# Multi-layer transformer with mixed attention chains and a 32-expert mixture

A Trainium2 kernel in Tile, and a series of changes to it. Each change is traced through the code, then its result is given.

Matrix products run on the tensor engine into two tags of four PSUM banks each, `"b"` and `"g"`, and the vector and scalar engines evacuate them. Expert weights, but for one tile of expert 1 (`spare`), are loaded by `nc.sync` into slots of [128, 4096] F32 in three pools, `ring` (3 slots), `ring2` (4) and `ring3` (1), chosen by `pick`, outside the dynamic loop from a running tile count. `pairs_of` unrolls the 32 experts in pairs; `gather` selects up to 64 tokens for each, and `expert` adds the results, but for those of the last expert, into `facc`. Between experts 19 and 20 a dynamic loop handles tokens beyond the capacity `CAP`, reading the expert number from `ti`. The scheduler derives the semaphore waits between conflicting accesses and the slot waits from the order in which the code accesses each tile.

## The inputs

The reference program's inputs, by name, type and shape:

~~~text
x: float32 [1, 256, 1024]
ln_in_g: float32 [1024]
ln_in_b: float32 [1024]
w_in: float32 [1, 1024, 5120]
b_gate: float32 [1, 2048]
lambda_q1: float32 [1, 64]
lambda_k1: float32 [1, 64]
lambda_q2: float32 [1, 64]
lambda_k2: float32 [1, 64]
subln_w: float32 [1, 128]
rel_bias: float32 [1, 8, 257]
w_branch_a: float32 [1, 512, 1024]
w_branch_b: float32 [1, 512, 1024]
w_out: float32 [1, 1024, 1024]
ln1_g: float32 [1, 1024]
ln1_b: float32 [1, 1024]
w_router: float32 [1, 1024, 32]
b_router: float32 [1, 32]
w_exp_in: float32 [1, 32, 1024, 2048]
b_exp_in: float32 [1, 32, 2048]
w_exp_out: float32 [1, 32, 1024, 1024]
b_exp_out: float32 [1, 32, 1024]
ln2_g: float32 [1, 1024]
ln2_b: float32 [1, 1024]
c_2: float32 [1, 1024]
ada_w_2: float32 [2, 1024, 6144]
ada_b_2: float32 [2, 6144]
norm_mix_2: float32 [2, 1024]
norm_mlp_2: float32 [2, 1024]
w_in_ab_2: float32 [1, 1024, 3584]
conv_w_2: float32 [1, 3, 512]
hg_norm_2: float32 [1, 512]
lb_logits_2: float32 [3, 512]
w_out_ab_2: float32 [1, 1024, 1024]
w_qkv_2: float32 [1, 1024, 3072]
q_norm_2: float32 [1, 64]
k_norm_2: float32 [1, 64]
w_out_c_2: float32 [1, 1024, 1024]
mlp_w1_2: float32 [2, 1024, 4096]
mlp_w2_2: float32 [2, 4096, 1024]
~~~

## The kernel

This version passes the check below. Parts that the changes do not touch are left out, as marked.

~~~python
import math
from contextlib import ExitStack
import concourse.bass as bass
import concourse.tile as tile
from concourse import mybir
from concourse.bass import ds
from concourse._compat import with_exitstack
F32 = mybir.dt.float32
F32R = mybir.dt.float32r
I32 = mybir.dt.int32
U32 = mybir.dt.uint32
AF = mybir.ActivationFunctionType
ALU = mybir.AluOpType
AX = mybir.AxisListType
ET = mybir.EngineType
NE = 32
CAP = 64
ALPHA = 2.0 ** 0.25
LAM_INIT = 0.8 - 0.6 * math.exp(0.0)
NEG = -1.0e30
class Fill:
    def __init__(self):
        self.q = []
        self.rate = 1.0
        self.due = 0.0
    def add(self, g):
        self.q.append(g)
    def tick(self):
        self.due += self.rate
        while self.due >= 1.0:
            self.due -= 1.0
            self.one()
# ... lines 33 to 40 left out
    def drain(self):
        while self.one():
            pass
        self.due = 0.0
class Spare:
    def __init__(self, first, second):
        self.first, self.second = first, second
# ... lines 48 to 60 left out
):
    nc = tc.nc
    V, S, G, T = nc.vector, nc.scalar, nc.gpsimd, nc.tensor
    PSUM = bass.MemoryType.PSUM
    const = ctx.enter_context(tc.tile_pool(name="const", bufs=1))
    act = ctx.enter_context(tc.tile_pool(name="act", bufs=1))
    ring = ctx.enter_context(tc.tile_pool(name="ring", bufs=3))
    wsp = ctx.enter_context(tc.tile_pool(name="wsp", bufs=2))
    t2 = ctx.enter_context(tc.tile_pool(name="t2", bufs=8))
    accp = ctx.enter_context(tc.tile_pool(name="accp", bufs=5))
    sm = ctx.enter_context(tc.tile_pool(name="sm", bufs=10))
    pp = ctx.enter_context(tc.tile_pool(name="pp", bufs=4, space=PSUM))
    dram = ctx.enter_context(tc.tile_pool(name="dram", bufs=1, space=bass.MemoryType.DRAM))
    def bank(name="bank", tag="b"):
        return pp.tile([128, 512], F32, tag=tag, name=name)
    def tmp(name, n=512, dt=F32):
        return t2.tile([128, 512], dt, tag="t", name=name)[:, :n]
    def small(name, n=32):
        return sm.tile([128, 64], F32, tag="m", name=name)[:, :n]
    def bc_rows(src, n):
        return bass.AP(tensor=src.tensor, offset=src.offset, ap=[[0, 128], [1, n]])
    def rows_of(src, n, w=128):
        return bass.AP(tensor=src.tensor, offset=src.offset, ap=[[w, n], [1, w]])
# ... lines 84 to 87 left out
    x_tm = act.tile([128, 2, 1024], F32, name="x_tm")
    h1 = act.tile([128, 2, 1024], F32, name="h1")
    bcs = act.tile([128, 2, 1024], F32, name="bcs")
# ... lines 91 to 94 left out
    ident = const.tile([128, 128], F32, name="ident")
# ... lines 96 to 98 left out
    def wload(src, shape_str, pool=None, parts=1, pin=False, **kw):
        s = (pool or ring).tile([128, 4096], F32, tag="w", name="w")
        n = 1
        for d in src.shape[1:]:
            n *= d
        view = s[:, 0:n].rearrange(shape_str, **kw)
        k = src.shape[1] // parts
        for i in range(parts):
            ins = nc.sync.dma_start(view[:, i * k:(i + 1) * k], src[:, i * k:(i + 1) * k])
            mark["SP"] = ins.ins
            if pin:
                keep(ins)
        return view
    def wcols(w, c0, ncol, k0=0, kc=8, pool=None, parts=1, pin=False):
        return wload(w[k0 * 128:(k0 + kc) * 128, c0:c0 + ncol].rearrange("(k p) n -> p k n", p=128),
                     "p (k n) -> p k n", k=kc, pool=pool, parts=parts, pin=pin)
# ... lines 115 to 119 left out
    raw1, raw2, rb = [accp.tile([128, 512], F32, tag="a", name=n) for n in ("raw1", "raw2", "rb")]
# ... lines 121 to 135 left out
    zero = const.tile([128, 1], F32, name="zero")
    V.memset(zero, 0.0)
    mhalf = const.tile([128, 1], F32, name="mhalf")
# ... lines 139 to 149 left out
    def rsqrt_g(dst, src, eps, scale=1.0):
        n = dst.shape[1]
        v = small("rsq_v", n)
        V.tensor_scalar(v, src, scale, eps, op0=ALU.mult, op1=ALU.add)
        mark["G"] = G.tensor_tensor(dst, v, mhalf.to_broadcast([128, n]), op=ALU.pow).ins
    def stats(src, t, mv, name):
        st = small(name + "st", 12).rearrange("p (a k) -> p a k", a=2)
        for a in range(2):
            V.bn_stats(st[:, a, :], src[:, a * 512:(a + 1) * 512])
        return V.bn_aggr(mv[:, t, :], st).ins
    def split(hi, lo, src):
        mark["S"] = S.copy(hi, src).ins
        mark["V"] = V.tensor_tensor(lo, src, hi.bitcast(F32), op=ALU.subtract).ins
        return mark["V"]
    def two(a, c):
        return a[:, c:c + 2, :].rearrange("p a t -> p (a t)")
# ... lines 166 to 176 left out
        def f(c, p):
            v = tmp("aff") if keep is None else two(keep, c)
            S.activation(v[:, 0:256], p[:, 0:256], AF.Identity, bias=b[:, c:c + 1], scale=g[:, c:c + 1])
            V.tensor_scalar(v[:, 256:512], p[:, 256:512], g[:, c + 1:c + 2], b[:, c + 1:c + 2],
                            op0=ALU.mult, op1=ALU.add)
            if xh is not None:
                return split(two(xh, c), two(xl, c), v)
        return f
    hold, ready, deferred = [], [], []
    def wsplit(ws, k, n0):
        if ready:
            return ready.pop(0)
        wh = wsp.tile([128, 2, 512], F32R, tag="wh", name="wh")
        wl = wsp.tile([128, 2, 512], F32R, tag="wl", name="wl")
# ... lines 191 to 214 left out
    def gemm_b(xh, xl, ws, n0, outs):
# ... lines 216 to 228 left out
        return last.ins
    def whole(ws, n0=0, ks=range(8)):
        return [(ws, k, n0, k) for k in ks]
    def gemm_wide(ah, al, tiles, outs, side=iter(()), done=lambda n, t: None, cut=False):
# ... lines 233 to 240 left out
    def pieces(n, t, split=True):
        return [slice(0, 256), slice(256, 512)] if split and n == 1 and t == 1 else [slice(0, 512)]
# ... lines 243 to 262 left out
    def banks(name):
        return [bank(name, "g") for _ in range(2)]
    st1 = ExitStack()
    st2 = ExitStack()
    ring2 = st2.enter_context(tc.tile_pool(name="ring2", bufs=4, reuse_waits="tile"))
    ring3 = st2.enter_context(tc.tile_pool(name="ring3", bufs=1, reuse_waits="tile"))
    p1 = st1.enter_context(tc.tile_pool(name="p1", bufs=1))
    bias_b0 = p1.tile([128, 5, 256], F32, name="bias")
    xhl = ring2.tile([128, 2, 8, 256], F32R, tag="w", name="xhl")
    ohl = ring2.tile([128, 2, 2, 4, 256], F32R, tag="w", name="ohl")
    qk = ring2.tile([128, 4096], F32, tag="w", name="qk")
    vab = ring2.tile([128, 4096], F32, tag="w", name="vab")
    wa_t1 = ring3.tile([128, 2, 4, 512], F32, tag="w", name="wa")
# ... lines 276 to 278 left out
    def bias_b(h):
        return bias_b0[:, h] if h < 5 else bias_b1[:, h - 5]
# ... lines 281 to 292 left out
    vT0 = const.tile([128, 16], F32, name="vT0")
# ... lines 294 to 299 left out
    def spread(*srcs, eng=nc.sync):
        for i, v in enumerate(srcs):
            n = 2048 // len(srcs)
            eng.dma_start(bflat[:, i * n:(i + 1) * n], bc_rows(v, n))
    slot_i = const.tile([128, 64], F32, name="slot_i")
# ... lines 305 to 315 left out
    def v_block(ws, dst):
        o = banks("vp")
        gemm_a(xh, xl, whole(ws), o)
        for t in range(2):
            S.copy(dst[:, t], o[t])
# ... lines 321 to 323 left out
    with tc.issue_after(first_end):
        vT = const.tile([128, 128], F32, name="vT")
# ... lines 326 to 328 left out
        abT = const.tile([128, 96], F32, name="abT")
# ... lines 330 to 333 left out
    with tc.issue_after(after_v):
# ... lines 335 to 337 left out
        extd = dram.tile([8, 384], F32, name="extd")
# ... lines 339 to 342 left out
    with tc.issue_after(after_v), tc.issue_after(after_s):
        u_lt = const.tile([128, 128], F32, name="u_lt")
        V.tensor_scalar(u_lt, jp[:, 0:128], 0.0, None, op0=ALU.is_gt)
        ones = const.tile([128, 128], F32, name="ones")
# ... lines 347 to 351 left out
    with tc.issue_after(after_v), tc.issue_after(first_move):
        lam = const.tile([128, 1], F32, name="lam")
# ... lines 354 to 359 left out
        sub8 = const.tile([128, 1], F32, name="sub8")
# ... lines 361 to 371 left out
    def scores(a, h, t):
        nk = 128 * (t + 1)
        ps = []
        for c in range(2):
            p = bank("sc")
            T.matmul(p[:, :nk], qkT[64 * c:64 * c + 64, a, h, t * 128:(t + 1) * 128],
                     qkT[64 * c:64 * c + 64, a + 1, h, 0:nk], start=True, stop=True)
            ps.append(p)
        return nk, ps
    def chain_a():
# ... lines 382 to 406 left out
        def third(u):
            t, h = u
            s, aT = held.pop(u)
            o = bank("oa")
            for kt in range(t + 1):
                T.matmul(o[:, 0:128], aT[:, kt * 128:(kt + 1) * 128], vA[:, kt, h * 128:(h + 1) * 128],
                         start=kt == 0, stop=kt == t)
            V.tensor_copy(oA[:, t, h * 128:(h + 1) * 128], o[:, 0:128])
            S.activation(s[:, 1, 0:128], o[:, 0:128], AF.Square, accum_out=ss[t][:, h:h + 1])
        def fin(t):
# ... lines 417 to 425 left out
            split(ohl[:, 0, 0, :, t * 128:(t + 1) * 128], ohl[:, 0, 1, :, t * 128:(t + 1) * 128],
                  v.rearrange("p (h q) -> p h q", h=4))
        for i in range(len(units) + 2):
            if i < len(units):
                first(units[i])
                yield
            if 0 < i <= len(units):
                second(units[i - 1])
            if i > 1:
# ... lines 435 to 440 left out
    def chain_b():
        pT, held = {}, {}
        def first(j, t):
            nk, ps = scores(2, j, t)
# ... lines 445 to 451 left out
        def second(j, t):
            s = held.pop((j, t))
            nk = 128 * (t + 1)
            if t == 0:
                pT[j] = [tmp("pT").rearrange("p (a q) -> p a q", a=2) for _ in range(2)]
            p = bank("bT")
            for c in range(2):
                for kt in range(t + 1):
                    T.transpose(p[:, c * 256 + kt * 128:c * 256 + (kt + 1) * 128],
                                s[:, c, kt * 128:(kt + 1) * 128], ident)
            for c in range(2):
                S.copy(pT[j][c][:, 0:t + 1, t * 128:(t + 1) * 128],
                       p[:, c * 256:c * 256 + nk].rearrange("p (a q) -> p a q", q=128))
        def third(j, t):
            if t:
                o = bank("ob")
                for c in range(2):
                    h = 2 * j + c
                    T.matmul(o[64 * c:64 * c + 64, 0:256], vB[:, 0, h * 64:(h + 1) * 64], pT[j][c][:, 0, :],
                             start=True, stop=False)
                    T.matmul(o[64 * c:64 * c + 64, 128:256], vB[:, 1, h * 64:(h + 1) * 64], pT[j][c][:, 1, 128:256],
                             start=False, stop=True)
                split(ohl[:, 1, 0, j, :], ohl[:, 1, 1, j, :], o[:, 0:256])
        units = [(j, t) for j in range(4) for t in range(2)]
        for i in range(len(units) + 2):
            if i < len(units):
                first(*units[i])
                yield
            if 0 < i <= len(units):
                second(*units[i - 1])
            if i > 1:
                third(*units[i - 2])
            yield
    silu_c = const.tile([128, 8], F32, name="silu_c")
    qsel = const.tile([128, 1], F32, name="qsel")
    V.tensor_reduce(qsel, ident[:, 0:128:32], axis=AX.X, op=ALU.add)
    modT = [const.tile([128, 48], F32, name=f"modT{l}") for l in range(2)]
    scl = [const.tile([128, 2, 8], F32, name=f"scl{l}") for l in range(2)]
    def ada_pool(pool, kp=4):
        return [lambda i: pool.tile([128, kp, 512], F32, tag="wa", name="wa"), True, kp]
    ada_ring = [lambda i: wa_t1[:, i], True, 4]
    pending = []
    def ada(items, late=True):
        def finish(l, j, acc, tag):
# ... lines 496 to 498 left out
            for q in range(4):
                T.matmul(p[:, q:q + 1], acc[:, q * 128:(q + 1) * 128], qsel, start=q == 0, stop=q == 3,
                         skip_group_check=True)
            V.tensor_tensor(modT[l][:, c:c + 4], p[:, 0:4], abT[:, 48 * l + c:48 * l + c + 4], op=ALU.add)
            if v in (1, 4) and hf:
# ... lines 504 to 506 left out
        def flush(h):
            if h[1] // 2 in (2, 5):
                pending.append(h)
            else:
                finish(*h)
        def load(l, j, i, pin=False):
# ... lines 513 to 518 left out
            return w
        held, got = [], None
        for n, (l, j, tag) in enumerate(items):
            if len(held) > 2:
                flush(held.pop(0))
            if late and n == len(items) - 1:
                while held:
                    flush(held.pop(0))
                yield
            if got is None:
                got = [load(l, j, i, True) for i in range(2)]
                yield
            kp = ada_ring[2]
            nxt = []
            pa = bank("adp", tag)
            for i in range(8 // kp):
                for r in range(kp):
                    k = kp * i + r
                    q = 32 * (k % 4)
                    T.matmul(pa[q:q + 32, :], silu_c[:, k:k + 1].to_broadcast([128, 32]), got[i][:, r, :],
                             start=k < 4, stop=k >= 4, skip_group_check=True)
                if i + 2 < 8 // kp:
                    got.append(load(l, j, i + 2))
                elif ada_ring[1] and n + 1 < len(items):
                    nxt.append(load(*items[n + 1][0:2], i + 2 - 8 // kp))
            acc = accp.tile([128, 512], F32, tag="a", name="adacc")
            S.copy(acc, pa)
            got = nxt or None
            held.append((l, j, acc, tag))
            yield
        for h in held:
            flush(h)
    late_rows = []
    def finish_rows(last=False):
        if last:
            late_rows.extend(gate_row(*h) for h in drain(iter(())))
        while late_rows:
            late_rows.pop(0)()
    def gate_cols(j):
        return gate[:, j // 6, 512 * (j % 2):512 * (j % 2) + 512]
    def gate_row(l, j, acc, tag):
        p = bank("ada", tag)
        g = gate_cols(j)
        keep(T.matmul(p, qsel.to_broadcast([128, 128]), acc, start=True, stop=True))
        return lambda: V.tensor_tensor(g, g, p, op=ALU.add)
    def drain_into(side):
        for _ in side:
            pass
    def drain(side):
        drain_into(side)
        taken = list(pending)
        pending.clear()
        return taken
# ... lines 572 to 596 left out
    rr = const.tile([128, 2, 32], F32, name="rr")
    gw = const.tile([128, 2, 32], F32, name="gw")
    cnt = const.tile([128, 32], F32, name="cnt")
    wr = const.tile([128, 8, 32], F32, name="wr")
    brt = const.tile([128, 32], F32, name="brt")
# ... lines 602 to 638 left out
    def evac_plain(c, p):
        split(two(xh, c), two(xl, c), p)
    fm(lambda t, c: mg[:, t, c * 128:(c + 1) * 128], evac_plain, "mT")
    wo = [wcols(w_out[0], 0, 1024, k0=4 * i, kc=4, pool=ring, pin=True) for i in range(2)]
    spread(ln1_g, ln1_b)
    o = [banks("wo") for _ in range(2)]
    def join(n, t):
        V.scalar_tensor_tensor(x_tm[:, t, 512 * n:512 * (n + 1)], x_tm[:, t, 512 * n:512 * (n + 1)], ALPHA, o[n][t],
                               op0=ALU.mult, op1=ALU.add)
    gemm_wide(xh, xl, [(wo[0], 0), (wo[1], 4)], o, done=join)
    lg = small("lg", 64).rearrange("p (t e) -> p t e", t=2)
    m8 = small("m8", 16).rearrange("p (t k) -> p t k", t=2)
    i8 = const.tile([128, 2, 8], U32, name="i8")
    f8 = small("f8", 16).rearrange("p (t k) -> p t k", t=2)
    Mr = const.tile([128, 2, 32], F32R, name="M")
    M = Mr.bitcast(F32)
# ... lines 655 to 658 left out
    bi = accp.tile([128, 512], F32, tag="a", name="bi")
    keep(nc.sync.dma_start(bi, b_exp_in[0].rearrange("e (q n) -> (e q) n", q=4)))
    first_acc = [(bank("pg", "g"), bank("pu", "g")) for _ in range(2)]
    def expert_bias(p, oh, q, pin=lambda i: i, halves=(0, 1)):
        for hv in halves:
            pin(T.matmul(p[64 * hv:64 * hv + 64, :], oh[:, q + hv:q + hv + 1].to_broadcast([128, 64]), bi,
                         start=True, stop=False))
    def first_bias(e, i, halves=(0, 1)):
        expert_bias(first_acc[e][i], ident[:, 4 * e:4 * e + 4], 2 * i, keep, halves)
# ... lines 668 to 671 left out
    for t in range(2):
        stats(x_tm[:, t], t, mv, "ln1")
        rsqrt_g(rs[:, t:t + 1], mv[:, t, 1:2], 1e-5)
        normed = V.tensor_scalar(x_tm[:, t], x_tm[:, t], mv[:, t, 0:1], rs[:, t:t + 1], op0=ALU.subtract, op1=ALU.mult).ins
    first_bias(0, 0)
    for t in range(2):
        for hf in range(2):
            p = bank("h1T")
            for c in range(4):
                keep(T.transpose(p[:, c * 128:(c + 1) * 128], x_tm[:, t, (4 * hf + c) * 128:(4 * hf + c + 1) * 128],
                                 ident))
            if hf:
# ... lines 684 to 686 left out
        if t == 0:
            with tc.issue_after(normed):
                V.tensor_tensor(h1[:, 0], x_tm[:, 0], bcs[:, 0], op=ALU.mult)
        for k in range(8):
            keep(T.matmul(pl[:, 32 * t:32 * t + 32], h1T[2 * t + k // 4][:, (k % 4) * 128:(k % 4 + 1) * 128], wr[:, k, :], start=k == 0,
                          stop=k == 7, skip_group_check=True))
        V.tensor_tensor(lg[:, t], pl[:, 32 * t:32 * t + 32], brt, op=ALU.add)
        V.max(m8[:, t], lg[:, t])
# ... lines 695 to 700 left out
    with tc.issue_after(mark["G"]):
        G.tensor_tensor(h1[:, 1], x_tm[:, 1], bcs[:, 0], op=ALU.mult)
        for t in (1, 0):
            G.tensor_tensor(h1[:, t], h1[:, t], bcs[:, 1], op=ALU.add)
    first_bias(0, 1)
    first_bias(1, 0)
    pr = bank("rank")
    keep(T.matmul(pr[:, 0:64], ur, Mr.rearrange("p t e -> p (t e)"), start=True, stop=False, skip_group_check=True))
    keep(T.matmul(pr[:, 32:64], onr, Mr[:, 0], start=False, stop=False, skip_group_check=True))
    keep(T.matmul(pr[:, 64:96], onr, Mr[:, 0], start=False, stop=False, skip_group_check=True))
    keep(T.matmul(pr[:, 64:96], onr, Mr[:, 1], start=False, stop=True, skip_group_check=True))
    V.scalar_tensor_tensor(rr, pr[:, 0:64].rearrange("p (t e) -> p t e", t=2), 1.0, M, op0=ALU.add, op1=ALU.mult)
    V.tensor_scalar(rr, rr, -1.0, None, op0=ALU.add)
    first_bias(1, 1)
    V.tensor_copy(cnt, pr[:, 64:96])
    st1.close()
    bo = []
    def load_bo():
        for n in range(2):
            bo.append(accp.tile([128, 512], F32, tag="a", name="bo")[0:32])
            nc.gpsimd.dma_start(bo[n], b_exp_out[0, :, 512 * n:512 * (n + 1)])
    n_tile = [0]
    def w_exp(e, only2=False):
        wi = w_exp_in[0, e] if isinstance(e, int) else w_exp_in[0, ds(e, 1)].rearrange("o k n -> (o k) n")
        wo_ = w_exp_out[0, e] if isinstance(e, int) else w_exp_out[0, ds(e, 1)].rearrange("o k n -> (o k) n")
        def pick():
            if only2:
                return ring2
            m = n_tile[0]
            n_tile[0] += 1
            return (ring2, ring, ring2, ring2, ring, ring3, ring, ring2)[m % 8] if m < 119 else (
                ring, ring, ring, ring2, ring2, ring3, ring2, ring2)[(m + 1) % 8]
        def tin(i):
            return wload(wi[i * 256:(i + 1) * 256, :].rearrange("(p r) n -> p r n", r=2), "p (r n) -> p r n", r=2,
                         pool=pick(), pin=not only2 and n_tile[0] <= 8,
                         parts=2 if isinstance(e, int) and e == NE - 1 and i > 1 else 1)
        def tout(i):
            return wload(wo_[i * 512:(i + 1) * 512, :].rearrange("(p r) n -> p r n", r=4), "p (r n) -> p r n", r=4,
                         pool=pick(), pin=not only2 and n_tile[0] <= 8,
                         parts=4 if isinstance(e, int) and e == NE - 1 and i == 1 else 1)
        def spare():
            src = wi[512:768, :].rearrange("(p r) n -> p r n", r=2)
            a = x_tm.rearrange("p t n -> p (t n)")
            b = [wsp.tile([128, 1024], F32, tag="wl", name="ws") for _ in range(2)]
            keep(nc.sync.dma_start(a, src[:, 0]))
            for q in range(2):
                keep(nc.sync.dma_start(b[q], src[:, 1, 1024 * q:1024 * (q + 1)]))
            return Spare(a, b)
        if isinstance(e, int) and e == 1:
            return [lambda: tin(0), lambda: tin(1), spare, lambda: tin(3)] + [lambda i=i: tout(i) for i in range(2)]
        return [lambda i=i: tin(i) for i in range(4)] + [lambda i=i: tout(i) for i in range(2)]
    def w_all(ld):
        w = [f() for f in ld]
        return w[0:4], w[4:6]
    def gather(rank_aps, pin=lambda i: i):
        n = len(rank_aps)
        xg = wsp.tile([128, 8, 128], F32, tag="wh", name="xg")
        sel = tmp("sel", 256).rearrange("p (t s) -> p t s", t=2)
# ... lines 759 to 763 left out
        for hf in range(2):
            p = bank("xg")
            for kc in range(4):
                i, r = divmod(4 * hf + kc, 2)
                for t in range(2):
                    pin(T.matmul(p[:, kc * 128:kc * 128 + w], h1[:, t, 256 * i + r:256 * (i + 1):2], sel[:, t, 0:w],
                                 start=t == 0, stop=t == 1))
            S.copy(xg[:, 4 * hf:4 * hf + 4, 0:w], p.rearrange("p (k s) -> p k s", k=4)[:, :, 0:w])
        return xg
    def spread_sel(rank_ap, gate_ap):
        sd = tmp("sd", 256).rearrange("p (t s) -> p t s", t=2)
        for t in range(2):
            for d_ in range(2):
                V.tensor_scalar(sd[:, t, d_ * 64:(d_ + 1) * 64], slot_i, rank_ap[:, t:t + 1], gate_ap[:, t:t + 1],
                                op0=ALU.is_equal, op1=ALU.mult)
        p2_ = bank("sT")
        for t in range(2):
            T.transpose(p2_[:, t * 128:(t + 1) * 128], sd[:, t], ident)
        sT = tmp("sTs", 256)
        S.copy(sT, p2_[:, 0:256])
        return sT
    def expert(xg, a, sel_, oh, tin, tout, mid=None, acc=None, sums=None, ahead=None):
        sT = sel_()
        pg_, pu_ = acc or (bank("pg", "g"), bank("pu", "g"))
        if acc is None:
            expert_bias(pg_, oh, 0)
            expert_bias(pu_, oh, 2)
        for i in range(4):
            for r, p, b0 in ((0, pg_, 0), (0, pu_, 1024), (1, pg_, 0), (1, pu_, 1024)) if i < 3 else (
                    (0, pg_, 0), (1, pg_, 0), (0, pu_, 1024), (1, pu_, 1024)):
                for hv in range(2):
                    up = T.matmul(p[64 * hv:64 * hv + 64, :], xg[:, 2 * i + r, a * 64:(a + 1) * 64],
                                  tin[i][:, r, b0 + hv * 512:b0 + (hv + 1) * 512], start=False, stop=i == 3 and r == 1)
            if i == 0:
                mark["up"] = up.ins
# ... lines 799 to 802 left out
        def take_sum(t, after):
            if sums is not None:
                with tc.issue_after(after):
                    for j in range(2):
# ... lines 807 to 827 left out
        for i in range(2):
            for r in range(4):
                for j in range(2):
                    T.matmul(py[64 * j:64 * j + 64, :], aT[:, r * 128 + i * 64:r * 128 + (i + 1) * 64],
                             tout[i][:, r, j * 512:(j + 1) * 512], start=i == 0 and r == 0, stop=i == 1 and r == 3)
        ys = tmp("ys")
        S.copy(ys, py)
        for t in range(2):
            pc = []
            for j in range(2):
                p = sums[t, j] if sums else bank("pc")
                T.matmul(p, sT[64 * j:64 * j + 64, t * 128:(t + 1) * 128], ys[64 * j:64 * j + 64, :],
                         start=not sums, stop=True)
                pc.append(p)
            for j in range(0 if sums else 2):
# ... lines 843 to 863 left out
    def ln2_rows():
        for i, v in enumerate((ln2_g, ln2_b)):
            for n in range(2):
                row = tmp("row")[0:1]
                nc.gpsimd.dma_start(row, rows_of(v[0:1, 512 * n:512 * (n + 1)], 1, 512))
                p = bank("row")
                T.matmul(p, ones[0:1, :], row, start=True, stop=True)
                S.copy(x_tm[:, i, 512 * n:512 * (n + 1)], p)
    def out_bias():
        pg = bank("gT")
# ... lines 874 to 877 left out
        for t in range(2):
            for n in range(2):
                p = bank("fi")
                T.matmul(p, gT[0:32, t * 128:(t + 1) * 128], bo[n], start=True, stop=True)
                f = facc[:, t, n * 512:(n + 1) * 512]
                V.tensor_tensor(f, f, p, op=ALU.add)
    tab = const.tile([128, 2, 16], F32, name="tab")
    ti = const.tile([128, 20], I32, name="ti")
    row_f = const.tile([128, 1], F32, name="row_f")
    lbl = const.tile([128, 2, 4], F32, name="lbl")
    late = ctx.enter_context(tc.tile_pool(name="late", bufs=1, side="right"))
    u_gt = late.tile([128, 128], F32R, name="u_gt")
    zmask = late.tile([128, 128], F32R, name="zmask")
    st_m = ExitStack()
    masks = st_m.enter_context(tc.tile_pool(name="mask", bufs=1, side="right")).tile([128, 5, 128], I32, name="masks")
    def later_consts():
        G.iota(row_f, pattern=[[1, 1]], base=0, channel_multiplier=1, allow_small_or_imprecise_dtypes=True)
        nb = small("nb", 32)
        V.tensor_scalar(nb, cnt, float(CAP), None, op0=ALU.is_gt)
        for m in (2, 3):
            V.scalar_tensor_tensor(nb, cnt, float(m * CAP), nb, op0=ALU.is_gt, op1=ALU.add)
        cum = small("cum", 32)
        V.tensor_tensor_scan(cum, ones[:, 0:32], nb, 0.0, op0=ALU.mult, op1=ALU.add)
        pre = small("pre", 32)
        V.tensor_tensor(pre, cum, nb, op=ALU.subtract)
        ia = tmp("ia").rearrange("p (j e) -> p j e", j=16)
        ib = tmp("ib").rearrange("p (j e) -> p j e", j=16)
        jb = slot_i[:, 0:16, None].to_broadcast([128, 16, 32])
        V.tensor_tensor(ia, jb, pre[:, None, :].to_broadcast([128, 16, 32]), op=ALU.is_ge)
        V.tensor_tensor(ib, jb, cum[:, None, :].to_broadcast([128, 16, 32]), op=ALU.is_lt)
        V.tensor_tensor(ia, ia, ib, op=ALU.mult)
        V.tensor_tensor(ib, ia, slot_i[:, None, 0:32].to_broadcast([128, 16, 32]), op=ALU.mult)
        V.tensor_reduce(tab[:, 0], ib, axis=AX.X, op=ALU.add)
        V.tensor_tensor(ib, ia, pre[:, None, :].to_broadcast([128, 16, 32]), op=ALU.mult)
        V.tensor_reduce(tab[:, 1], ib, axis=AX.X, op=ALU.add)
        V.tensor_tensor(tab[:, 1], slot_i[:, 0:16], tab[:, 1], op=ALU.subtract)
        V.tensor_scalar(tab[:, 1], tab[:, 1], 1.0, float(CAP), op0=ALU.add, op1=ALU.mult)
        V.tensor_copy(ti[:, 0:16], tab[:, 0])
        V.tensor_copy(ti[:, 16:17], cum[:, 31:32])
        jp2 = tmp("jp2", 128, I32)
        G.iota(jp2, pattern=[[1, 128]], base=0, channel_multiplier=-1)
        V.tensor_scalar(u_gt, jp2, 0.0, None, op0=ALU.is_lt)
        V.tensor_scalar(zmask, jp2, 0.0, NEG, op0=ALU.is_le, op1=ALU.mult)
        col = tmp("col", 128, I32)
        G.iota(col, pattern=[[1, 128]], base=0, channel_multiplier=0)
        row_i = small("row_i", 1).bitcast(I32)
        G.iota(row_i, pattern=[[1, 1]], base=0, channel_multiplier=1)
        for i, sh in enumerate((4, 3, 2, 1, 0)):
            ci, ri = tmp("ci", 128, I32), small("ri", 1).bitcast(I32)
            V.tensor_scalar(ci, col, sh, None, op0=ALU.arith_shift_right)
            V.tensor_scalar(ri, row_i, sh, None, op0=ALU.arith_shift_right)
            rf = small("rf", 1)
            V.tensor_copy(rf, ri)
            V.tensor_scalar(masks[:, i, :], ci, rf, None, op0=ALU.is_equal)
        for i in range(4):
            V.tensor_tensor(masks[:, i, :], masks[:, i, :], masks[:, i + 1, :], op=ALU.subtract)
            V.tensor_tensor(masks[:, i, :], masks[:, i, :], u_lt, op=ALU.mult)
        lb = small("lb", 12).rearrange("p (a c) -> p a c", a=3)
        lmx = small("lmx", 4)
        lt = vT[:, 88:100].rearrange("p (a c) -> p a c", a=3)
        V.tensor_tensor(lmx, lt[:, 0], lt[:, 1], op=ALU.max)
        V.tensor_tensor(lmx, lmx, lt[:, 2], op=ALU.max)
        V.tensor_tensor(lb, lt, lmx[:, None, :].to_broadcast([128, 3, 4]), op=ALU.subtract)
        S.activation(lb, lb, AF.Exp)
        lsum = small("lsum", 4)
        V.tensor_tensor(lsum, lb[:, 0], lb[:, 1], op=ALU.add)
        V.tensor_tensor(lsum, lsum, lb[:, 2], op=ALU.add)
        V.reciprocal(lsum, lsum)
        V.tensor_tensor(lbl[:, 0], lb[:, 0], lsum, op=ALU.mult)
        V.tensor_scalar(lbl[:, 1], lbl[:, 0], -1.0, 1.0, op0=ALU.mult, op1=ALU.add)
    sums, xg1 = {}, []
    def after_first():
        with tc.issue_after(mark["up"]):
            xg1.append(gather([rr[:, :, 1]]))
        facc_init()
    last_acc, last_sel = [], []
    def before_last():
        ee = NE - 1
        with tc.issue_after(mark["ups"]):
            last_acc.extend([bank("pg", "g"), bank("pu", "g")])
            for i in range(2):
                expert_bias(last_acc[i], ident[:, 4 * ee:4 * ee + 4], 2 * i)
            last_sel.append(spread_sel(rr[:, :, ee], gw[:, :, ee]))
    def pairs_of(e0, e1, xg, got=None):
        for e in range(e0, e1, 2):
            nxt = None
            for a in range(2):
                ee = e + a
                ld = w_exp(ee)
                if got is not None:
                    w = got + [f() for f in ld[3:]]
                    got = None
                    tin, tout = w[0:4], w[4:6]
                else:
                    tin, tout = w_all(ld)
                if ee == 1:
                    xg = xg1.pop()
                mid = {0: after_first, 2: load_bo, 4: ln2_rows, 6: out_bias}.get(ee)
                acc = first_acc[ee] if ee < 2 else last_acc if ee == NE - 1 else None
                expert(xg, a if e else 0, last_sel.pop if ee == NE - 1 else lambda: spread_sel(rr[:, :, ee], gw[:, :, ee]),
                       ident[:, 4 * ee:4 * ee + 4], tin, tout, mid, acc, sums if ee == NE - 1 else None,
                       before_last if ee == NE - 2 else None)
                if a == 0 and e + 2 < NE:
                    with tc.issue_after(mark["up"]):
                        nxt = gather([rr[:, :, e + 2 + b] for b in range(2)])
            xg = nxt
            if e == 0:
                later_consts()
        return xg
    xg = pairs_of(0, 20, xg)
    got = [f() for f in w_exp(20)[0:3]]
    with tc.issue_after(mark["SP"]):
        n_over = nc.values_load(ti[0:1, 16:17], min_val=0, max_val=15)
    with tc.For_i(0, n_over, 1) as it:
        eo = nc.values_load(ti[0:1, ds(it, 1)], engines=(ET.SP,), min_val=0, max_val=NE - 1)
        cur = small("cur", 2)
        V.tensor_copy(cur, tab[:, :, ds(it, 1)].rearrange("p a o -> p (a o)"))
        oh = small("oh", 32)
        V.tensor_scalar(oh, slot_i[:, 0:32], cur[:, 0:1], None, op0=ALU.is_equal)
        e4, ohc = small("e4", 4), small("ohc", 4)
# ... lines 998 to 1006 left out
        xo = gather([rk])
        tin, tout = w_all(w_exp(eo, only2=True))
        expert(xo, 0, lambda: spread_sel(rk, gk), ohc, tin, tout)
    pairs_of(20, NE, xg, got)
    w_ahead = [wcols(w_in_ab_2[0], 2048, 512), wcols(w_in_ab_2[0], 1536, 512), wcols(w_in_ab_2[0], 2560, 512)]
    st2.close()
    xr = facc
    st3 = ExitStack()
    p3 = st3.enter_context(tc.tile_pool(name="p3", bufs=1, reuse_waits="tile"))
    xhl = p3.tile([128, 2, 8, 256], F32R, name="xhl3")
    xh, xl = xhl[:, 0], xhl[:, 1]
    def norm_fm(l, i, ws, side, tag="b", rtag="g", order=((0, 0), (0, 1), (1, 0), (1, 1)),
# ... lines 1019 to 1023 left out
        sp = [[wsp.tile([128, 2, 512], F32R, tag=w, name=w) for w in ("wh", "wl")] for _ in range(2)]
# ... lines 1025 to 1027 left out
        if early:
            for q in range(2):
                keep(S.copy(sp[q][0], ws[:, 2 * q:2 * q + 2, 0:512]))
            rows.append(gate_row(*gates.pop(0)))
        for n, t in order:
            if (n, t) == order[2] and not early:
                keep(S.copy(sp[0][0], ws[:, 0:2, 0:512]))
            for cs in pieces(n, t, not early):
                cols = slice(n * 512 + cs.start, n * 512 + cs.stop)
                q = n + (cs.start > 0)
                keep(S.activation(h1[:, t, cols], xr[:, t, cols], AF.Square, scale=1.0 / 32.0,
                                  accum_out=ss[:, t, q:q + 1]))
        if not early:
            keep(S.copy(sp[1][0], ws[:, 2:4, 0:512]))
        for n, t in order:
# ... lines 1043 to 1045 left out
        for t in range(2):
            nv = V.scalar_tensor_tensor(v[:, t:t + 1], ss[:, t, 0:1], 1e-6, ss[:, t, 1:2], op0=ALU.add, op1=ALU.add)
            if t == 1 and not early:
                nv = V.tensor_tensor(v[:, t:t + 1], v[:, t:t + 1], ss[:, t, 2:3], op=ALU.add)
            last = G.tensor_tensor(rs[:, t:t + 1], v[:, t:t + 1], mhalf, op=ALU.pow)
            half = slice(128 * t, 128 * (t + 1))
            keep(T.matmul(pb[:, half], rs[:, t:t + 1].to_broadcast([128, 128]), ident, start=t == 0, stop=t == 1,
                          skip_group_check=True))
        S.copy(rb, pb[:, 0:256])
        for g in gates:
            rows.append(gate_row(*g))
        with tc.issue_after(nv.ins):
            V.tensor_tensor(sp[0][1], ws[:, 0:2, 0:512], sp[0][0].bitcast(F32), op=ALU.subtract)
# ... lines 1059 to 1065 left out
        def col(a, c):
            return a[:, c:c + 1]
# ... lines 1068 to 1085 left out
    def mlp(l, last, w_first, items, then=lambda side: None):
        with tc.tile_pool(name="pm", bufs=2, reuse_waits="tile") as pm, tc.tile_pool(name="ram", bufs=2, reuse_waits="tile") as ram:
            ada_ring[:] = ada_pool(ram)
            acc = [[bank("acc") for _ in range(2)] for _ in range(2)]
            def up(f):
# ... lines 1091 to 1095 left out
                hh = pm.tile([128, 2, 4, 256], F32R, tag="hh", name="hh")
# ... lines 1097 to 1118 left out
    p4 = st.enter_context(tc.tile_pool(name="p4", bufs=1, reuse_waits="tile"))
    hq, hk, hb, hE, hM = [p4.tile([128, 4, 256], F32, name=f"fq{i}") for i in range(5)]
    yhl = p4.tile([128, 2, 8, 256], F32R, name="yhl")
    yh, yl = yhl[:, 0], yhl[:, 1]
    vv, sg_ = h1[:, 0].rearrange("p (t n) -> p t n", t=2), h1[:, 1].rearrange("p (t n) -> p t n", t=2)
    AT = p4.tile([128, 2, 4, 128], F32, name="AT")
    A01 = p4.tile([128, 4, 128], F32, name="A01")
    uu = p4.tile([128, 4, 258], F32, name="uu")
    cvs = [p4.tile([128, 512], F32, name=f"cv{m}") for m in range(2)]
# ... lines 1128 to 1147 left out
    ada_ring[:] = ada_pool(st.enter_context(tc.tile_pool(name="ra4", bufs=2, reuse_waits="tile")))
# ... lines 1149 to 1170 left out
    def flat(a):
        return a.rearrange("p h t -> p (h t)")
# ... lines 1173 to 1178 left out
    def upper(a, sz):
        return a.rearrange("p (n s) -> p n s", s=sz)[:, :, sz // 2:]
# ... lines 1181 to 1269 left out
    for t in range(2):
        S.copy(vv[:, t], o[t])
    next(ada1, None)
    o = hg_cols(3072, "hg", wide=True)
# ... lines 1274 to 1300 left out
    def proj_out(l, ah, al, w, order, side):
        tiles = [(wcols(w, 0, 1024, k0=4 * i, kc=4), 4 * i) for i in order]
        o = [banks("po") for _ in range(2)]
        gemm_wide(ah, al, tiles, o, side, lambda n, t: resid(o[n][t], t, n, 0), cut=True)
        w_first = wcols(mlp_w1_2[l], 0, 512)
        norm_fm(l, 1, w_first, side)
        return w_first
    def second_norm(side):
        w = [wcols(w_qkv_2[0], 1024 * i, 512) for i in range(2)]
        norm_fm(1, 0, w[0], side, "g", "b")
        return w
# ... lines 1312 to 1316 left out
    p5 = st.enter_context(tc.tile_pool(name="p5", bufs=1, reuse_waits="tile"))
    vv = h1
    qk5 = p5.tile([128, 2, 2, 512], F32, name="qk5")
    qkT5 = p5.tile([128, 2, 8, 256], F32, name="qkT5")
    ohl5 = p5.tile([128, 2, 8, 256], F32R, name="ohl5")
    io = st_m.enter_context(tc.tile_pool(name="io", bufs=1, side="right")).tile([128, 2, 128], F32R, name="io")
# ... lines 1323 to 1325 left out
    zp = st.enter_context(tc.tile_pool(name="zp", bufs=2, reuse_waits="tile"))
    ada_ring[:] = ada_pool(st.enter_context(tc.tile_pool(name="ra5", bufs=2)), 2)
    ada1 = ada([(1, j, "g" if j > 9 else "b") for j in (7, 8, 9, 10, 11)])
    next(ada1, None)
    def qk_half(i, hf):
# ... lines 1331 to 1334 left out
        def evac():
            for t in range(2):
# ... lines 1337 to 1339 left out
                V.tensor_reduce(ss5[hf][:, i, t], sq.rearrange("p (h d) -> p h d", h=8), axis=AX.X, op=ALU.add)
        deferred.append(evac)
    def v_half(hf):
        wv = wcols(w_qkv_2[0], 2048 + 512 * hf, 512)
        o = banks("v5")
        gemm_a(xh, xl, whole(wv), o)
        for t in range(2):
            S.copy(vv[:, t, 512 * hf:512 * (hf + 1)], o[t])
    ss5 = [small("ss5", 32).rearrange("p (i t h) -> p i t h", i=2, t=2) for _ in range(2)]
    def chain_s(hf):
# ... lines 1350 to 1360 left out
        for i in range(2):
            def ev(c, p, i=i):
                V.tensor_scalar(two(qkT5[:, i], 4 * hf + c), p, vT[:, 101 + i:102 + i],
                                0.125 if i == 0 else 1.0, op0=ALU.mult, op1=ALU.mult)
            fm(lambda t, c, i=i: qk5[:, i, t, c * 128:(c + 1) * 128], ev, "qkT5", n=4)
            yield
        held = {}
        def first(c):
            Z = zp.tile([128, 2, 384], F32, tag="Z", name="Z")
            E = zp.tile([128, 2, 384], F32, tag="E", name="E")
            L = zp.tile([128, 2, 384], F32, tag="L", name="L")
            pzs = []
            for a in range(2):
                pz = bank("pz")
                q_ = qkT5[64 * a:64 * a + 64, 0, c]
                k_ = qkT5[64 * a:64 * a + 64, 1, c]
                T.matmul(pz[:, 0:256], k_[:, 0:128], q_, start=True, stop=False, skip_group_check=True)
                T.matmul(pz[:, 256:384], k_[:, 128:256], q_[:, 128:256], start=False, stop=False,
                         skip_group_check=True)
                T.matmul(pz.rearrange("p (a k) -> p a k", a=2)[:, :, 0:128], ident_r,
                         zmask[:, None, :].to_broadcast([128, 2, 128]), start=False, stop=True, skip_group_check=True)
                S.activation(E[:, a], pz[:, 0:384], AF.Abs)
                pzs.append(pz)
            S.activation(E, E, AF.Exp, scale=-1.0)
            S.activation(E, E, AF.Ln, bias=1.0)
            for a in range(2):
                V.scalar_tensor_tensor(L[:, a], pzs[a][:, 0:384], 0.0, E[:, a], op0=ALU.max, op1=ALU.add)
                V.scalar_tensor_tensor(Z[:, a], pzs[a][:, 0:384], 0.0, E[:, a], op0=ALU.min, op1=ALU.subtract)
            Lh, Ll = [zp.tile([128, 2, 384], F32R, tag=n[0], name=n) for n in ("Eh", "Ll")]
            split(Lh, Ll, L)
            held[c] = Z, (Lh, Ll)
        def second(c):
            Z, Ls = held[c]
            p0, p1 = [bank("pl").rearrange("p (a k) -> p a k", a=2) for _ in range(2)]
            p1 = p1[:, :, 0:128]
            for i, l in enumerate(Ls):
                T.matmul(p0, u_gt, l[:, :, 0:256], start=i == 0, stop=False, skip_group_check=True)
                T.matmul(p0[:, :, 128:256], ones_r, l[:, :, 256:384], start=False, stop=i == 1, skip_group_check=True)
                T.matmul(p1, u_gt, l[:, :, 256:384], start=i == 0, stop=i == 1, skip_group_check=True)
            V.tensor_tensor(Z[:, :, 0:256], Z[:, :, 0:256], p0, op=ALU.subtract)
            V.tensor_tensor(Z[:, :, 256:384], Z[:, :, 256:384], p1, op=ALU.subtract)
            S.activation(Z, Z, AF.Exp)
        def third(c):
            Z, _ = held.pop(c)
            po = bank("po5")
            for a in range(2):
                h = 2 * c + a
                T.matmul(po[64 * a:64 * a + 64, 0:256], vv[:, 0, h * 64:(h + 1) * 64], Z[:, a, 0:256],
                         start=True, stop=False)
                T.matmul(po[64 * a:64 * a + 64, 128:256], vv[:, 1, h * 64:(h + 1) * 64], Z[:, a, 256:384],
                         start=False, stop=True)
            split(ohl5[:, 0, c], ohl5[:, 1, c], po[:, 0:256])
        for i in range(6):
            if i < 4:
                first(4 * hf + i)
                yield
            if 0 <= i - 1 < 4:
                second(4 * hf + i - 1)
                yield
            if 0 <= i - 2 < 4:
# ... lines 1421 to 1442 left out
_INS = ['x', 'ln_in_g', 'ln_in_b', 'w_in', 'b_gate', 'lambda_q1', 'lambda_k1', 'lambda_q2', 'lambda_k2',
# ... lines 1444 to 1447 left out
_OUTS = [((1, 256, 1024), 'float32')]
def kernel(**inputs):
# ... lines 1450 to 1456 left out
    for name in _INS:
        a = _np.ascontiguousarray(inputs[name])
        arrays[f"in_{name}_dram"] = a
        args.append(nc.dram_tensor(f"in_{name}_dram", a.shape, _mybir.dt.from_np(a.dtype), kind="ExternalInput").ap())
    for i, (shape, dtype) in enumerate(_OUTS):
        dt = _mybir.dt.from_np(_np.dtype(dtype))
        args.append(nc.dram_tensor(f"out_{i}_dram", shape, dt, kind="ExternalOutput").ap())
# ... lines 1464 to 1468 left out
~~~

## The check

Each version is built for the chip and then run in the instruction-level simulator with its race detector on. The run must end, and the outputs must be finite and agree with the reference within bounds. A version can fail by a data race (a PSUM bank conflict among them), a semaphore race, a deadlock, NaN or inf, wrong values, a read of memory that it has not written, or a refusal by the build. The simulator fills memory that was never written with NaN and refuses most reads of bytes that still belong to an earlier tile. Tile gives a tile its slot at its first write; tiles of one tag take their slots in the order in which the code first writes them, while other ready work may be reordered; a deadlock over slots is found when the kernel is built.

## Change 1, to the kernel above

~~~diff
--- before.py
+++ after.py
@@ -725,11 +725,11 @@
         wo_ = w_exp_out[0, e] if isinstance(e, int) else w_exp_out[0, ds(e, 1)].rearrange("o k n -> (o k) n")
         def pick():
             if only2:
-                return ring2
+                return ring3
             m = n_tile[0]
             n_tile[0] += 1
-            return (ring2, ring, ring2, ring2, ring, ring3, ring, ring2)[m % 8] if m < 119 else (
-                ring, ring, ring, ring2, ring2, ring3, ring2, ring2)[(m + 1) % 8]
+            return ((ring2, ring, ring2, ring2, ring, ring3, ring, ring2) if m < 16 else
+                    (ring2, ring, ring2, ring2, ring, ring2, ring3, ring))[m % 8]
         def tin(i):
             return wload(wi[i * 256:(i + 1) * 256, :].rearrange("(p r) n -> p r n", r=2), "p (r n) -> p r n", r=2,
                          pool=pick(), pin=not only2 and n_tile[0] <= 8,
@@ -958,18 +958,16 @@
             for i in range(2):
                 expert_bias(last_acc[i], ident[:, 4 * ee:4 * ee + 4], 2 * i)
             last_sel.append(spread_sel(rr[:, :, ee], gw[:, :, ee]))
-    def pairs_of(e0, e1, xg, got=None):
+    def pairs_of(e0, e1, xg, got=()):
+        got = list(got)
         for e in range(e0, e1, 2):
             nxt = None
             for a in range(2):
                 ee = e + a
-                ld = w_exp(ee)
-                if got is not None:
-                    w = got + [f() for f in ld[3:]]
-                    got = None
-                    tin, tout = w[0:4], w[4:6]
-                else:
-                    tin, tout = w_all(ld)
+                w = got[0:6]
+                got = got[6:]
+                w = w + [f() for f in w_exp(ee)[len(w):]]
+                tin, tout = w[0:4], w[4:6]
                 if ee == 1:
                     xg = xg1.pop()
                 mid = {0: after_first, 2: load_bo, 4: ln2_rows, 6: out_bias}.get(ee)
@@ -985,7 +983,7 @@
                 later_consts()
         return xg
     xg = pairs_of(0, 20, xg)
-    got = [f() for f in w_exp(20)[0:3]]
+    got = [f() for f in w_exp(20) + w_exp(21)[0:1]]
     with tc.issue_after(mark["SP"]):
         n_over = nc.values_load(ti[0:1, 16:17], min_val=0, max_val=15)
     with tc.For_i(0, n_over, 1) as it:
~~~

The change moves the overflow loop's weights from `ring2` to `ring3`, gives `pick` a new pool rotation, and loads all of expert 20 plus one tile of expert 21 before the loop. Two things are to be checked: whether the tiles in `got` leave the `ring3` slot free throughout the loop, and whether `pairs_of` hands each prefetched tile to its own expert in order.

Experts 0 to 19 call `pick` six times each, except expert 1, whose third entry is `spare`: 20 × 6 − 1 = 119. The seven tiles of `got` have m = 119 to 125, so m % 8 is 7, 0, 1, 2, 3, 4, 5. The tuple for m ≥ 16 gives `ring`, `ring2`, `ring`, `ring2`, `ring2`, `ring`, `ring2`: three of 3 `ring` slots, four of 4 `ring2` slots, none of `ring3`. The tile of m = 118 used `ring3`, and expert 19 reads it ahead of the loop. The loop's six tiles pass through that slot in turn, since each weight matmul of `expert` reads one `tin[i]` or `tout[i]` only. The next `ring3` tile, m = 126, is first written after them.

In `pairs_of`, expert 20 takes `got[0:6]`, and `w_exp(20)[6:]` is empty. Expert 21 takes the seventh tile and adds the five of `w_exp(21)[1:]`. All other experts start from an empty list and load six. Each tile is loaded once, in its expert's order.

Verdict: it passes the check.

Result: the version passed the check.

## Change 2, to the kernel above

~~~diff
--- before.py
+++ after.py
@@ -465,12 +465,11 @@
         def third(j, t):
             if t:
                 o = bank("ob")
-                for c in range(2):
-                    h = 2 * j + c
-                    T.matmul(o[64 * c:64 * c + 64, 0:256], vB[:, 0, h * 64:(h + 1) * 64], pT[j][c][:, 0, :],
-                             start=True, stop=False)
-                    T.matmul(o[64 * c:64 * c + 64, 128:256], vB[:, 1, h * 64:(h + 1) * 64], pT[j][c][:, 1, 128:256],
-                             start=False, stop=True)
+                for u, q0 in ((0, 0), (1, 128)):
+                    for c in range(2):
+                        h = 2 * j + c
+                        T.matmul(o[64 * c:64 * c + 64, q0:256], vB[:, u, h * 64:(h + 1) * 64], pT[j][c][:, u, q0:256],
+                                 start=u == 0, stop=u == 1)
                 split(ohl[:, 1, 0, j, :], ohl[:, 1, 1, j, :], o[:, 0:256])
         units = [(j, t) for j in range(4) for t in range(2)]
         for i in range(len(units) + 2):
@@ -717,7 +716,7 @@
     bo = []
     def load_bo():
         for n in range(2):
-            bo.append(accp.tile([128, 512], F32, tag="a", name="bo")[0:32])
+            bo.append(x_tm[0:32, 0, 512 * n:512 * (n + 1)])
             nc.gpsimd.dma_start(bo[n], b_exp_out[0, :, 512 * n:512 * (n + 1)])
     n_tile = [0]
     def w_exp(e, only2=False):
@@ -1369,18 +1368,17 @@
             Z = zp.tile([128, 2, 384], F32, tag="Z", name="Z")
             E = zp.tile([128, 2, 384], F32, tag="E", name="E")
             L = zp.tile([128, 2, 384], F32, tag="L", name="L")
-            pzs = []
-            for a in range(2):
-                pz = bank("pz")
-                q_ = qkT5[64 * a:64 * a + 64, 0, c]
-                k_ = qkT5[64 * a:64 * a + 64, 1, c]
-                T.matmul(pz[:, 0:256], k_[:, 0:128], q_, start=True, stop=False, skip_group_check=True)
-                T.matmul(pz[:, 256:384], k_[:, 128:256], q_[:, 128:256], start=False, stop=False,
+            pzs = [bank("pz") for _ in range(2)]
+            qs, ks = [[qkT5[64 * a:64 * a + 64, i, c] for a in range(2)] for i in range(2)]
+            for a, pz in enumerate(pzs):
+                T.matmul(pz[:, 0:256], ks[a][:, 0:128], qs[a], start=True, stop=False, skip_group_check=True)
+            for a, pz in enumerate(pzs):
+                T.matmul(pz[:, 256:384], ks[a][:, 128:256], qs[a][:, 128:256], start=False, stop=False,
                          skip_group_check=True)
+            for a, pz in enumerate(pzs):
                 T.matmul(pz.rearrange("p (a k) -> p a k", a=2)[:, :, 0:128], ident_r,
                          zmask[:, None, :].to_broadcast([128, 2, 128]), start=False, stop=True, skip_group_check=True)
                 S.activation(E[:, a], pz[:, 0:384], AF.Abs)
-                pzs.append(pz)
             S.activation(E, E, AF.Exp, scale=-1.0)
             S.activation(E, E, AF.Ln, bias=1.0)
             for a in range(2):
@@ -1403,12 +1401,11 @@
         def third(c):
             Z, _ = held.pop(c)
             po = bank("po5")
-            for a in range(2):
-                h = 2 * c + a
-                T.matmul(po[64 * a:64 * a + 64, 0:256], vv[:, 0, h * 64:(h + 1) * 64], Z[:, a, 0:256],
-                         start=True, stop=False)
-                T.matmul(po[64 * a:64 * a + 64, 128:256], vv[:, 1, h * 64:(h + 1) * 64], Z[:, a, 256:384],
-                         start=False, stop=True)
+            for u, q0 in ((0, 0), (1, 128)):
+                for a in range(2):
+                    h = 2 * c + a
+                    T.matmul(po[64 * a:64 * a + 64, q0:256], vv[:, u, h * 64:(h + 1) * 64],
+                             Z[:, a, 256 * u:256 + 128 * u], start=u == 0, stop=u == 1)
             split(ohl5[:, 0, c], ohl5[:, 1, c], po[:, 0:256])
         for i in range(6):
             if i < 4:
~~~

The change interleaves the two halves' matmuls in `chain_b` and `chain_s`, and puts the `bo` rows in `x_tm` instead of `accp` tiles. Two things are to be checked: whether the `bo` rows in `x_tm` stay intact from `load_bo` until `out_bias` reads them, and whether each accumulation in `o`, `pz` and `po` keeps its partial sums under the new order of `start` flags.

`load_bo` is the `mid` of expert 2: its DMAs put the 32 rows of `b_exp_out` into `x_tm[0:32, 0, ...]`, columns 0 to 1023. `ln2_rows` is the `mid` of expert 4. For `i` = 0 it spreads `ln2_g` over 128 partitions, and `S.copy(x_tm[:, i, 512 * n:512 * (n + 1)], p)` writes both halves of `x_tm[:, 0]`, rows 0 to 31 included. `out_bias` is the `mid` of expert 6, where `bo[n]` is the moving operand. The accesses to `x_tm` are kept in this code order, so nothing races, but all 32 rows then hold `ln2_g`.

In `o` and `po` the halves occupy partitions 0–63 and 64–127, and each `pz` is a bank of its own. The Trainium skill's page "PSUM — Partial Sum Buffer" confines the clearing by a first matmul to its bank and written quadrants, so these sums survive the new order.

The fault is the first place: `out_bias` adds to `facc` a weighted sum of 32 copies of `ln2_g` instead of the experts' biases, and the output is wrong.

Verdict: it gives wrong values.

Result: the version gave wrong values.

~~~text
output 0 (1, 256, 1024): relative error 2.479e-01 (under 2e-2 is asked for); farthest at (0, 234, 183): 121.11480712890625 for -811.6509399414062
~~~

## Change 3, to the kernel above

~~~diff
--- before.py
+++ after.py
@@ -465,12 +465,11 @@
         def third(j, t):
             if t:
                 o = bank("ob")
-                for c in range(2):
-                    h = 2 * j + c
-                    T.matmul(o[64 * c:64 * c + 64, 0:256], vB[:, 0, h * 64:(h + 1) * 64], pT[j][c][:, 0, :],
-                             start=True, stop=False)
-                    T.matmul(o[64 * c:64 * c + 64, 128:256], vB[:, 1, h * 64:(h + 1) * 64], pT[j][c][:, 1, 128:256],
-                             start=False, stop=True)
+                for u, q0 in ((0, 0), (1, 128)):
+                    for c in range(2):
+                        h = 2 * j + c
+                        T.matmul(o[64 * c:64 * c + 64, q0:256], vB[:, u, h * 64:(h + 1) * 64], pT[j][c][:, u, q0:256],
+                                 start=u == 0, stop=u == 1)
                 split(ohl[:, 1, 0, j, :], ohl[:, 1, 1, j, :], o[:, 0:256])
         units = [(j, t) for j in range(4) for t in range(2)]
         for i in range(len(units) + 2):
~~~

The change reorders the four matmuls of `third` in `chain_b`, so that both halves `c` do key block 0 before either does key block 1. Two things are to be checked: whether the second half's `start` matmul leaves the first half's partial sum in `o` able to accumulate, and whether the slices by `u` and `q0` pair the same `vB` and `pT` blocks as before.

Half `c` writes partitions `64 * c:64 * c + 64` of the one bank `o`. At `u` = 0 each half issues a `start` matmul over columns 0:256, and at `u` = 1 each adds on columns 128:256 with `start` false. Half 1's `start` now falls between half 0's two matmuls. By the Trainium skill's page "PSUM — Partial Sum Buffer", a first matmul clears written-bits only in its bank and in the 32-partition quadrants it writes. Half 1 writes quadrants 2 and 3, while half 0's sum lies in quadrants 0 and 1. Its bits stay set, and its second matmul accumulates.

`tmp("pT")` has 512 columns split by `a=2`, so a block is 256 wide. At `u` = 0, `q0` = 0, `vB[:, 0]` meets all 256 columns of block 0. At `u` = 1, `q0` = 128, `vB[:, 1]` meets columns 128:256 of block 1 and lands in the same columns of `o`. Columns 0:128 of block 1, which `second` never writes, are never read. The products and destinations are those of the kernel before the edit, and `split` follows all four.

Verdict: it passes the check.

Result: the version passed the check.

## Change 4, on top of change 3

~~~diff
--- before.py
+++ after.py
@@ -1368,18 +1368,17 @@
             Z = zp.tile([128, 2, 384], F32, tag="Z", name="Z")
             E = zp.tile([128, 2, 384], F32, tag="E", name="E")
             L = zp.tile([128, 2, 384], F32, tag="L", name="L")
-            pzs = []
-            for a in range(2):
-                pz = bank("pz")
-                q_ = qkT5[64 * a:64 * a + 64, 0, c]
-                k_ = qkT5[64 * a:64 * a + 64, 1, c]
-                T.matmul(pz[:, 0:256], k_[:, 0:128], q_, start=True, stop=False, skip_group_check=True)
-                T.matmul(pz[:, 256:384], k_[:, 128:256], q_[:, 128:256], start=False, stop=False,
+            pzs = [bank("pz") for _ in range(2)]
+            qs, ks = [[qkT5[64 * a:64 * a + 64, i, c] for a in range(2)] for i in range(2)]
+            for a, pz in enumerate(pzs):
+                T.matmul(pz[:, 0:256], ks[a][:, 0:128], qs[a], start=True, stop=False, skip_group_check=True)
+            for a, pz in enumerate(pzs):
+                T.matmul(pz[:, 256:384], ks[a][:, 128:256], qs[a][:, 128:256], start=False, stop=False,
                          skip_group_check=True)
+            for a, pz in enumerate(pzs):
                 T.matmul(pz.rearrange("p (a k) -> p a k", a=2)[:, :, 0:128], ident_r,
                          zmask[:, None, :].to_broadcast([128, 2, 128]), start=False, stop=True, skip_group_check=True)
                 S.activation(E[:, a], pz[:, 0:384], AF.Abs)
-                pzs.append(pz)
             S.activation(E, E, AF.Exp, scale=-1.0)
             S.activation(E, E, AF.Ln, bias=1.0)
             for a in range(2):
@@ -1402,12 +1401,11 @@
         def third(c):
             Z, _ = held.pop(c)
             po = bank("po5")
-            for a in range(2):
-                h = 2 * c + a
-                T.matmul(po[64 * a:64 * a + 64, 0:256], vv[:, 0, h * 64:(h + 1) * 64], Z[:, a, 0:256],
-                         start=True, stop=False)
-                T.matmul(po[64 * a:64 * a + 64, 128:256], vv[:, 1, h * 64:(h + 1) * 64], Z[:, a, 256:384],
-                         start=False, stop=True)
+            for u, q0 in ((0, 0), (1, 128)):
+                for a in range(2):
+                    h = 2 * c + a
+                    T.matmul(po[64 * a:64 * a + 64, q0:256], vv[:, u, h * 64:(h + 1) * 64],
+                             Z[:, a, 256 * u:256 + 128 * u], start=u == 0, stop=u == 1)
             split(ohl5[:, 0, c], ohl5[:, 1, c], po[:, 0:256])
         for i in range(6):
             if i < 4:
~~~

The change reorders the matmuls of `first` and `third` in `chain_s`, so that the two halves `a` alternate at each step. Two things are to be checked: whether both `pz` banks can be open together within the four slots of `pp`, and whether the halves of `po` accumulate independently with `Z` slices that match their `vv` blocks.

`bank("pz")` draws on tag `"b"` of `pp`, with `bufs=4`. `first` writes the two banks in the order `a` = 0, 1 and takes no other bank. One `Exp` and one `Ln` cover both halves of `E`, and only then do the `V.scalar_tensor_tensor` lines read `pzs[0]` and `pzs[1]`, so both banks were already open together in the version it starts from. Two of four slots suffice. Within each bank the order remains `start` on 0:256, then 256:384, then the mask added on 0:128 and 256:384.

In `third`, half `a` writes partitions `64 * a:64 * a + 64` of `po`. The Trainium skill's page "PSUM — Partial Sum Buffer" says a first matmul clears written-bits only in the quadrants it writes. The `start` of `a` = 1 clears quadrants 2 and 3 and leaves the sum of `a` = 0 in quadrants 0 and 1. The slice `256 * u:256 + 128 * u` is 0:256 for `vv[:, 0]` and 256:384 for `vv[:, 1]`. Their widths, 256 and 128, match `po` columns 0:256 and 128:256, so each block meets its own values.

Verdict: it passes the check.

Result: the version passed the check.

## Change 5, on top of change 4

~~~diff
--- before.py
+++ after.py
@@ -724,11 +724,11 @@
         wo_ = w_exp_out[0, e] if isinstance(e, int) else w_exp_out[0, ds(e, 1)].rearrange("o k n -> (o k) n")
         def pick():
             if only2:
-                return ring2
+                return ring3
             m = n_tile[0]
             n_tile[0] += 1
-            return (ring2, ring, ring2, ring2, ring, ring3, ring, ring2)[m % 8] if m < 119 else (
-                ring, ring, ring, ring2, ring2, ring3, ring2, ring2)[(m + 1) % 8]
+            return ((ring2, ring, ring2, ring2, ring, ring3, ring, ring2) if m < 16 else
+                    (ring2, ring, ring2, ring2, ring, ring2, ring3, ring))[m % 8]
         def tin(i):
             return wload(wi[i * 256:(i + 1) * 256, :].rearrange("(p r) n -> p r n", r=2), "p (r n) -> p r n", r=2,
                          pool=pick(), pin=not only2 and n_tile[0] <= 8,
~~~

The change sends the overflow loop's weights to `ring3` instead of `ring2` and gives `pick` a new rotation from tile 16 on, while three tiles of expert 20 are still prefetched. Two things are to be checked: whether no tile in `got` occupies `ring3` during the loop, and whether the loop's six weight tiles can pass in turn through the one slot of `ring3`.

Expert 1's `spare` skips `pick`, so experts 0 to 19 draw 20 × 6 − 1 = 119 tiles. The three tiles of `got` are m = 119, 120, 121, at indices 7, 0, 1 of the tuple for m ≥ 16: `ring`, `ring2`, `ring`. The tile of m = 118, at index 6, is in `ring3`; it is the last weight tile of expert 19, whose matmuls are traced ahead of the loop and release it. The next `ring3` tile, m = 126, is first written after the loop's. The slot is free for the loop.

In the loop, `only2` returns `ring3` before `n_tile` changes, and `w_all` issues six single loads on `nc.sync`. Load k + 1 waits until tile k is released. The weight matmuls of `expert` go through `tin[0]` to `tin[3]`, then `tout[0]` and `tout[1]`, each reading one weight tile, so the readers of tile k need no later tile. They run on the tensor engine, which the waiting load does not hold. Each tile is consumed, released and replaced, and all six pass through one slot.

Verdict: it passes the check.

Result: the version passed the check.

## Change 6, on top of change 1

~~~diff
--- before.py
+++ after.py
@@ -725,11 +725,11 @@
         wo_ = w_exp_out[0, e] if isinstance(e, int) else w_exp_out[0, ds(e, 1)].rearrange("o k n -> (o k) n")
         def pick():
             if only2:
-                return ring3
+                return ring2
             m = n_tile[0]
             n_tile[0] += 1
-            return ((ring2, ring, ring2, ring2, ring, ring3, ring, ring2) if m < 16 else
-                    (ring2, ring, ring2, ring2, ring, ring2, ring3, ring))[m % 8]
+            return (ring2, ring, ring2, ring2, ring, ring3, ring, ring2)[m % 8] if m < 119 else (
+                ring, ring, ring, ring2, ring2, ring3, ring2, ring2)[(m + 1) % 8]
         def tin(i):
             return wload(wi[i * 256:(i + 1) * 256, :].rearrange("(p r) n -> p r n", r=2), "p (r n) -> p r n", r=2,
                          pool=pick(), pin=not only2 and n_tile[0] <= 8,
~~~

The change restores the original `pick` rotation and puts the overflow loop's weights back in `ring2`, while the seven-tile prefetch ahead of the loop stays. Two things are to be checked: whether the tiles in `got` leave `ring2` a slot through which the loop's six weight tiles can pass, and whether the seven prefetched tiles fit the slots of `ring`, `ring2` and `ring3` together.

Expert 1's `spare` skips `pick`, so 20 × 6 − 1 = 119 tiles precede `got`, whose tiles are m = 119 to 125. All take the second tuple, at `(m + 1) % 8` = 0 to 6: `ring`, `ring`, `ring`, `ring2`, `ring2`, `ring3`, `ring2`. `ring2` then has 3 of its 4 slots held, by two tiles of expert 20 and the first of expert 21. The loop's six tiles all go to `ring2`, so its body occupies all four slots. It is scheduled as one unit and starts only when those four are free; one is.

The seven tiles do fit, as 3 + 3 + 1 slots of `ring`, `ring2` and `ring3`, and so they are all held when the loop is due.

They are released only by the matmuls of experts 20 and 21, traced after the loop. Those that read `tin` tiles accumulate in banks of tag `"g"`, whose first writes come in code order behind the loop's own `"g"` banks, and those that read `tout` tiles need their results through `aT`. The loop waits for three slots, the slots for those matmuls, and the matmuls for the loop: a deadlock found at the build.

Verdict: it deadlocks.

Result: the version deadlocked.

~~~text
DeadlockException: Deadlock detected!
Tile w_4880 (needed by I-4817, BassTileLoopBlock from kernel.py::989) is waiting for a slot of tag 'w' (without tag= or offset=, a tile's tag is its name) of pool 'ring2' (bufs=4); only 3 of that tag's slots are held (by w_4795, w_4797, w_4801), but this control-flow block can't start until as many are free as its body uses.
Tile w_5108 (needed by I-5109, InstDMACopy from kernel.py::107) is waiting for a slot of tag 'w' (without tag= or offset=, a tile's tag is its name) of pool 'ring' (bufs=3); all of that tag's slots are held by w_4789, w_4791, w_4793.
Tile w_5212 (needed by I-5213, InstDMACopy from kernel.py::107) is waiting for a slot of tag 'w' (without tag= or offset=, a tile's tag is its name) of pool 'ring3' (bufs=1); all of that tag's slots are held by w_4799.
[cut]
~~~
